# A change to a kernel

A Trainium2 kernel in raw Bass. Each change is traced through the code before it is run; then its result is given, and at the end why.

## The inputs

From the reference program:

~~~python
D_MODEL = 1024
BATCH = 1
SEQ = 1024
DEPTH = 1
HEAD_DIM = 128
ATTN_GROUPS = ((128, 1), (512, 4), (2048, 16))
N_GROUPS = 3
HEADS_PER_GROUP = 4
ATTN_QKV_W = N_GROUPS * HEADS_PER_GROUP * HEAD_DIM
ATTN_OUT = HEADS_PER_GROUP * HEAD_DIM
CONV_CH = 512
CONV_WIDTH = 31
N_MEM = 256
N_XHEADS = 4
XATTN_W = N_XHEADS * HEAD_DIM
N_BRANCH = 3
D_FF = 2816
FFN_CONV_WIDTH = 3
N_BUCKETS = 32
MAX_DISTANCE = 2048
N_REL_HEADS = N_GROUPS * HEADS_PER_GROUP
RMS_EPS = 1e-6
LN_EPS = 1e-5
N_IN = 3 * ATTN_QKV_W + 2 * CONV_CH + XATTN_W + N_BRANCH * D_MODEL
IN_SPLITS = (ATTN_QKV_W, 2 * ATTN_QKV_W, 3 * ATTN_QKV_W,
             3 * ATTN_QKV_W + CONV_CH, 3 * ATTN_QKV_W + 2 * CONV_CH,
             3 * ATTN_QKV_W + 2 * CONV_CH + XATTN_W)
kernel_name = "hybrid_gated_dilated_conformer_block"
_drawn_inputs = setup_inputs
def setup_inputs(seed: int = 0) -> dict:
    key = jax.random.key(seed)
    ks = iter(jax.random.split(key, 32))
    nrm = lambda shape, scale: scale * jax.random.normal(next(ks), shape, jnp.float32)
    L = DEPTH
    return {
        "x": nrm((BATCH, SEQ, D_MODEL), 1.0),
        "mem": nrm((BATCH, N_MEM, D_MODEL), 1.0),
        "rel_bias_table": nrm((N_BUCKETS, N_REL_HEADS), 0.2),
        "attn_norm_w": 1.0 + nrm((L, D_MODEL), 0.02),
        "w_in": nrm((L, D_MODEL, N_IN), D_MODEL ** -0.5),
        "b_gate": nrm((L, N_BRANCH * D_MODEL), 0.02),
        "q_norm_w": 1.0 + nrm((L, N_GROUPS, HEAD_DIM), 0.02),
        "k_norm_w": 1.0 + nrm((L, N_GROUPS, HEAD_DIM), 0.02),
        "w_attn_o": nrm((L, ATTN_OUT, D_MODEL), ATTN_OUT ** -0.5),
        "conv_dw_w": nrm((L, CONV_WIDTH, CONV_CH), CONV_WIDTH ** -0.5),
        "conv_dw_b": nrm((L, CONV_CH), 0.02),
        "conv_ln_w": 1.0 + nrm((L, CONV_CH), 0.02),
        "conv_ln_b": nrm((L, CONV_CH), 0.02),
        "w_conv_o": nrm((L, CONV_CH, D_MODEL), CONV_CH ** -0.5),
        "mem_norm_w": 1.0 + nrm((L, D_MODEL), 0.02),
        "w_mem_kv": nrm((L, D_MODEL, 2 * XATTN_W), D_MODEL ** -0.5),
        "xq_norm_w": 1.0 + nrm((L, HEAD_DIM), 0.02),
        "xk_norm_w": 1.0 + nrm((L, HEAD_DIM), 0.02),
        "w_cross_o": nrm((L, XATTN_W, D_MODEL), XATTN_W ** -0.5),
        "w_out": nrm((L, D_MODEL, D_MODEL), D_MODEL ** -0.5),
        "ffn_norm_w": 1.0 + nrm((L, D_MODEL), 0.02),
        "w_up": nrm((L, D_MODEL, 2 * D_FF), D_MODEL ** -0.5),
        "ffn_conv_w": nrm((L, FFN_CONV_WIDTH, 2 * D_FF), FFN_CONV_WIDTH ** -0.5),
        "ffn_conv_b": nrm((L, 2 * D_FF), 0.02),
        "w_down": nrm((L, D_FF, D_MODEL), D_FF ** -0.5),
    }
def setup_inputs(seed=0):
    import zlib
    import numpy as np
    out = dict(_drawn_inputs(seed))
    spreads = {}
    factors = {'rel_bias_table': 4.21,
     'attn_norm_w': 6.904,
     'b_gate': 8.0,
     'q_norm_w': 8.0,
     'k_norm_w': 8.0,
     'conv_dw_b': 22.068,
     'conv_ln_w': 33.485,
     'conv_ln_b': 35.491,
     'mem_norm_w': 8.0,
     'xq_norm_w': 8.0,
     'xk_norm_w': 8.0,
     'ffn_norm_w': 15.25,
     'ffn_conv_b': 15.006}
    for name, (base, spread) in spreads.items():
        noise = np.random.default_rng([zlib.crc32(name.encode()), seed]).standard_normal(out[name].shape)
        drawn = base * np.exp(spread * noise) if base else spread * noise
        out[name] = __import__('jax').numpy.asarray(drawn.astype(out[name].dtype))
    for name, factor in factors.items():
        out[name] = (out[name] * factor).astype(out[name].dtype)
    return out
~~~

## The kernel

This version passes the check below. Parts that the changes do not touch are left out, as marked.

~~~python
import math
from contextlib import ExitStack
import numpy as np
import concourse.bass as bass
from concourse import mybir
F32 = mybir.dt.float32
F32R = mybir.dt.float32r
ALU = mybir.AluOpType
ACT = mybir.ActivationFunctionType
AX = mybir.AxisListType
P = 128
S = 1024
D = 1024
NT = S // P
KT = D // P
CW = 512
# ... lines 17 to 24 left out
FT = CONV_CH // P
# ... lines 26 to 28 left out
NU = D_FF // P
# ... lines 30 to 44 left out
V_DW_B = V_XK + 1
# ... lines 46 to 85 left out
def build(nc, x, mem, rel_bias_table, attn_norm_w, w_in, b_gate, q_norm_w, k_norm_w, w_attn_o, conv_dw_w,
# ... lines 87 to 93 left out
    with ctx:
        bottom = (nc.sbuf_base + 63) // 64 * 64
        def at(name, offset, shape, dt=F32):
            return nc.alloc_sbuf_tensor_at(name, [P] + shape, dt, offset=bottom + offset)
        slot_bytes = CW * 4
        stage = at("stage", 0, [RING, CW])
        whi = at("whi", RING * slot_bytes, [RING, CW], F32R)
        wlo = at("wlo", 2 * RING * slot_bytes, [RING, CW], F32R)
        ACTS = 3 * RING * slot_bytes
        act_hi = at("act_hi", ACTS, [KT, S], F32R)
        act_lo = at("act_lo", ACTS + KT * S * 4, [KT, S], F32R)
        SMALL = ACTS + 2 * KT * S * 4
# ... lines 106 to 119 left out
        FREE = (STATS + 536 + 511) // 512 * 512
# ... lines 121 to 124 left out
        group_out = [nc.dram_tensor(f"group_out{g}", (S, NH * HD + 2 * NH), F32).ap() for g in range(NG)]
        h_dram = nc.dram_tensor("h_scratch", (S, D), F32).ap()
# ... lines 127 to 129 left out
        w_hi = sem("w_hi")
# ... lines 131 to 141 left out
        def split_lo(dve, turn, pos):
            dve.wait_ge(w_hi, RING * turn + pos + 1)
            nc.vector.tensor_tensor(wlo[:, pos, :], stage[:, pos, :], whi[:, pos, :].bitcast(F32),
                              ALU.subtract).then_inc(w_lo[pos % 2], 1)
# ... lines 146 to 163 left out
        for b, gate in enumerate((2, 1, 0)):
# ... lines 165 to 181 left out
        def token_gemm(pe, index, turn, lhs, first, last, between=None):
            if index >= 2:
                pe.wait_ge(gemm_freed, index - 1)
            for k in range(KT):
# ... lines 186 to 190 left out
                elif k == KT - 1:
# ... lines 192 to 194 left out
        def wait_gemm(eng, index):
# ... lines 196 to 201 left out
            elif chunk == BASE_GLU // RING:
# ... lines 203 to 227 left out
        class Rows:
            def __init__(self, before, rows, junk, tiles, batch, wcol, hi, lo, stat=0, banks=lambda b: (4, 5, 6, 7)):
                self.rows, self.junk, self.tiles, self.batch, self.wcol = rows, junk, tiles, batch, wcol
                self.hi, self.lo, self.stat, self.banks = hi, lo, stat, banks
# ... lines 232 to 243 left out
        def rows_pool(pool, r, b):
            s = slice(r.stat + b * r.batch, r.stat + (b + 1) * r.batch)
            pool.wait_ge(row_ss, r.tile0 + (b + 1) * r.batch)
            nc.gpsimd.tensor_scalar(row_meansq[:, s], row_sumsq[:, s], 1.0 / D, RMS_EPS, ALU.mult,
                                    ALU.add).then_inc(row_ms, 1)
# ... lines 249 to 266 left out
        def rows_parts(r, b, which):
            for k in which:
# ... lines 269 to 271 left out
                yield n, w, psum[:, r.bank(b, k), 0:r.batch * P], r.hi[:, k, cols], r.lo[:, k, cols]
        def rows_act_hi(act, r, b, which=range(KT)):
            for n, w, src, hi, _ in rows_parts(r, b, which):
                act.wait_ge(row_tr, n + 1)
                nc.scalar.activation(hi, src, ACT.Copy, scale=w).then_inc(row_hi, 1)
        def rows_dve_lo(dve, r, b, which=range(KT)):
            for n, w, src, hi, lo in rows_parts(r, b, which):
                dve.wait_ge(row_hi, n + 1)
                nc.vector.scalar_tensor_tensor(lo, src, w, hi.bitcast(F32), ALU.mult,
                                               ALU.subtract).then_inc(row_lo, 1)
# ... lines 282 to 296 left out
        new_kv = [at("new_" + name, FREE + 74752 + i * 4096, shape, F32R) for i, (name, shape) in enumerate(MEM_KV)]
# ... lines 298 to 365 left out
        def norm_dve_sum(dve, n, sq):
            dve.wait_ge(hn_sq, n + 1)
            nc.vector.tensor_reduce(sumsq[:, 0:NH], sq[:].rearrange("p (h d) -> p h d", h=NH), AX.X,
                                    ALU.add).then_inc(hn_ss, 1)
        def norm_pool(pool, n):
            pool.wait_ge(hn_ss, n + 1)
            nc.gpsimd.tensor_scalar(meansq[:, 0:NH], sumsq[:, 0:NH], 1.0 / HD, RMS_EPS, ALU.mult,
                                    ALU.add).then_inc(hn_ms, 1)
# ... lines 374 to 392 left out
        def norm_act_hi(act, n, wcol, hi, free=None):
# ... lines 394 to 396 left out
            nc.scalar.activation(hi, bank2_heads, ACT.Copy, scale=vecs[:, wcol:wcol + 1]).then_inc(hn_hi, 1)
        def norm_dve_lo(dve, n, wcol, hi, lo):
            dve.wait_ge(hn_hi, n + 1)
            nc.vector.scalar_tensor_tensor(lo, bank2_heads, vecs[:, wcol:wcol + 1], hi.bitcast(F32), ALU.mult,
                                           ALU.subtract).then_inc(hn_lo, 1)
        def values_hi(act, n, index, hi):
            wait_gemm(act, index)
            nc.scalar.copy(hi, psum[:, index % 2, :]).then_inc(v_hi_done, 1)
        def values_lo(dve, n, index, hi, lo):
            dve.wait_ge(v_hi_done, n + 1)
            nc.vector.tensor_tensor(lo, psum[:, index % 2, :], hi.bitcast(F32), ALU.subtract).then_inc(gemm_freed, 1)
# ... lines 408 to 531 left out
        off = FREE
        kT = [at("k_hi", off, [NH, S], F32R), at("k_lo", off + 16384, [NH, S], F32R)]
        vT = [at("v_hi", off + 32768, [NT, CW], F32R), at("v_lo", off + 49152, [NT, CW], F32R)]
        bact = [at("bact_hi", FREE, [FT, S], F32R), at("bact_lo", FREE + 16384, [FT, S], F32R)]
        mkT = [at("mk_hi", FREE + 32768, [NH, N_MEM], F32R), at("mk_lo", FREE + 36864, [NH, N_MEM], F32R)]
        mv = [at("mv_hi", FREE + 40960, [MT, CW], F32R), at("mv_lo", FREE + 45056, [MT, CW], F32R)]
        off += 65536
        sq = at("sq", off, [CW])
        qn = at("qn", off + 2048, [CW])
        qT = [at("q_hi", off + 4096, [NH, P], F32R), at("q_lo", off + 6144, [NH, P], F32R)]
        sc = at("sc", off + 8192, [NH, 2 * P])
        hankel = at("hankel", off + 8192, [NH, 2 * P])
        pt = [at("pt_hi", off + 12288, [2 * NH * P], F32R), at("pt_lo", off + 16384, [2 * NH * P], F32R)]
        bias = at("bias", off + 20480, [NH, 2 * P])
        ob = at("ob", off + 24576, [2, CW])
        merged = at("merged", FREE + 32768, [KT, S])
# ... lines 548 to 550 left out
        X_ROWS = FREE + 65536 + FT * (S + 32) * 4 + 2 * S * 4
        x_sq = at("x_sq", X_ROWS, [CW])
        x_qn = at("x_qn", X_ROWS + 2048, [CW])
        glu_sig = at("glu_sig", FREE, [FT, S])
# ... lines 555 to 600 left out
        def feature_half(pe, bank, slots, acts, f, half, first, last, done, between=None):
            for k, s in enumerate(slots):
# ... lines 603 to 611 left out
                elif half == 1 and k == len(slots) - 1:
# ... lines 613 to 615 left out
        def wait_feature(eng, done, n):
# ... lines 617 to 619 left out
            elif chunk == 0:
# ... lines 621 to 625 left out
        def gate_features(pe, before, slots, step=None, start=0):
            for f in range(start, 4):
# ... lines 628 to 630 left out
                for half in range(2):
                    feature_half(pe, n % 2 * 2, slots, act_pair, f, half, f == 0 and half == 0,
                                 f == 3 and half == 1, gate_done,
                                 step and (lambda k, base=(2 * f + half) * KT: step(base + k)))
# ... lines 635 to 643 left out
        u = at("u", FREE + 65536, [FT, S + 32])
        acc = at("acc", FREE + 65536 + FT * (S + 32) * 4, [S])
# ... lines 646 to 651 left out
        acc_odd = at("acc_odd", FREE + 65536 + FT * (S + 32) * 4 + 4096, [S])
        conv_taps = [[(f, tap) for tap in reversed(range(CONV_W))] for f in range(FT)]
        def in_turn(a, b):
            return [step for pair in zip(a, b) for step in pair]
# ... lines 656 to 663 left out
        def conv_step(dve, n):
            f, tap = conv_list[n]
            w, total, src = conv_weight(f, tap), conv_sum[f], u[:, f, tap:tap + S]
            if tap < CONV_W - 1 and (f, tap + 1) in conv_list:
                dve.wait_ge(conv_done, conv_list.index((f, tap + 1)) + 1)
            if tap == CONV_W - 1:
# ... lines 670 to 675 left out
                step = nc.vector.tensor_scalar(total, src, w, vecs[:, V_DW_B + f:V_DW_B + f + 1], ALU.mult, ALU.add)
            else:
                step = nc.vector.scalar_tensor_tensor(u[:, f, 0:S] if tap == 0 else total, src, w, total,
                                                      ALU.mult, ALU.add)
            step.then_inc(conv_done, 1)
        conv_steps = iter(range(N_CONV))
        def conv(dve, count):
            for _, n in zip(range(count), conv_steps):
# ... lines 684 to 850 left out
        def tiles_dve(dve, part, free_time):
            first, end = part[0], part[-1] + 1
            for i in range(first, end + 4):
# ... lines 854 to 876 left out
                if tl:
# ... lines 878 to 881 left out
                    if tl.kind == "Q":
# ... lines 883 to 887 left out
                        nc.vector.tensor_tensor(src, heads_scores[:, :, 0:tl.width], bias[:, :, 2 * P - tl.width:],
                                                ALU.add).then_inc(s_read, 1)
# ... lines 890 to 896 left out
                if tl:
                    c = NH * tl.width
                    dve.wait_ge(pt_hi_done, tl.a + 1)
                    nc.vector.tensor_tensor(tl.pt[1][:, 0:c], banks(5)[:, 0:c], tl.pt[0][:, 0:c].bitcast(F32),
                                            ALU.subtract).then_inc(pt_lo_done, 1)
# ... lines 902 to 906 left out
                if tl:
                    dve.wait_ge(b_hi, tl.t + 1)
                    nc.vector.tensor_tensor(bact_tile(1, tl.t), bank_channels(7), bact_tile(0, tl.t).bitcast(F32),
                                            ALU.subtract).then_inc(b_lo, 1)
# ... lines 911 to 945 left out
        def glu_stage():
# ... lines 947 to 967 left out
            def vector(dve):
# ... lines 969 to 971 left out
                for f in range(4):
# ... lines 973 to 976 left out
                    nc.vector.tensor_tensor(u[:, f, PAD:PAD + S], banks(4 + f % 2 * 2), glu_sig[:, f, :],
# ... lines 978 to 1004 left out
        gbuf = at("gbuf", FREE + 65536, [4, S])
        off = FREE + 65536 + FT * (S + 32) * 4
        nrm = at("nrm", off, [CW])
        swz = at("swz", off + 2048, [2, FT, P])
        grp = at("grp", FREE + 65536 + 16384, [2, NG, CW])
        gstat = at("gstat", FREE + 65536 + 3 * S * 4, [NG, NT, 2 * NH])
        c_low, c_total, c_recip = (at(name, FREE + 65536 + 3 * S * 4 + 768 + i * 128, [NT, NH])
                                   for i, name in enumerate(("c_low", "c_total", "c_recip")))
        c_shift, c_exp, c_le, c_f = (at(name, FREE + 65536 + 3 * S * 4 + 1152 + i * 384, [NG, NT, NH])
                                     for i, name in enumerate(("c_shift", "c_exp", "c_le", "c_f")))
# ... lines 1015 to 1050 left out
        def channels_norm_dve(dve, q):
# ... lines 1052 to 1057 left out
            if q >= 2:
                t = q - 2
                dve.wait_ge(b_hi, NT + t + 1)
                nc.vector.tensor_tensor(bact_tile(1, t), swz[:, t % 2], bact_tile(0, t).bitcast(F32),
                                        ALU.subtract).then_inc(b_lo, 1)
            if q < NT:
# ... lines 1064 to 1066 left out
                nc.vector.tensor_scalar(nrm[:], psum[:, 4 + q % 2, :], m[:, 0:1], m[:, 3:4], ALU.subtract,
                                        ALU.mult).then_inc(ln_normed, 1)
        def channels_norm_pool(pool, q):
            if q < NT:
                m = moments[:, q % 2, :]
                pool.wait_ge(ln_aggr, q + 1)
                nc.gpsimd.tensor_scalar(m[:, 2:3], m[:, 1:2], 1.0, LN_EPS, ALU.mult, ALU.add).then_inc(ln_eps, 1)
# ... lines 1074 to 1103 left out
        def group_weights_dve(dve):
            def chained(ins, n):
                ins.then_inc(cmb_step, 1)
# ... lines 1107 to 1113 left out
            for g in range(NG):
                last = nc.vector.tensor_tensor(c_shift[:, g], c_low[:], neg[:, g], ALU.subtract)
# ... lines 1116 to 1120 left out
            chained(nc.vector.tensor_tensor(c_total[:], c_le[:, 0], c_le[:, 1], ALU.add), 4)
            chained(nc.vector.tensor_tensor(c_total[:], c_total[:], c_le[:, 2], ALU.add), 5)
# ... lines 1123 to 1126 left out
        def groups_mean_dve(dve, q):
# ... lines 1128 to 1130 left out
            if q < NT:
                dve.wait_ge(cmb_first, q + 1)
                mean = grp[:, q % 2, 0, :]
                for g in (1, 2):
                    if g == 2:
                        dve.wait_ge(cmb_part, q + 1)
                    for h in range(NH):
                        cols = slice(h * HD, (h + 1) * HD)
                        last = nc.vector.scalar_tensor_tensor(mean[:, cols], grp[:, q % 2, g, cols],
                                                              c_f[:, g, q, h:h + 1], mean[:, cols], ALU.mult, ALU.add)
                    last.then_inc(cmb_part if g == 1 else cmb_done, 1)
            if 1 <= q <= NT:
                t = q - 1
                dve.wait_ge(b_hi, 2 * NT + t + 1)
                nc.vector.tensor_tensor(bact_tile(1, t), bank_channels(4 + t % 2), bact_tile(0, t).bitcast(F32),
                                        ALU.subtract).then_inc(b_lo, 1)
# ... lines 1147 to 1188 left out
        def merged_lo(dve, ks):
            for k in ks:
                dve.wait_ge(m_hi, k + 1)
                nc.vector.tensor_tensor(act_lo[:, k, :], merged[:, k, :], act_hi[:, k, :].bitcast(F32),
                                        ALU.subtract).then_inc(m_lo, 1)
# ... lines 1194 to 1198 left out
        def branch_stage(b, gate):
# ... lines 1200 to 1204 left out
            def quarters(a):
                return a.rearrange("p (a c) -> p a c", c=S // 4)
# ... lines 1207 to 1230 left out
            def gate_sigmoid(act, f):
# ... lines 1232 to 1235 left out
                elif b == 0 and f < 4:
# ... lines 1237 to 1267 left out
            def gpsimd(pool):
                for q in range(NT):
                    prep_pool(pool, q)
                if b == 2:
                    for f in POOL_SUMS:
                        pool.wait_ge(prod_done, before + f + 1)
                        nc.gpsimd.tensor_tensor(merged[:, f, :], merged[:, f, :], gbuf[:, f % 4, :],
                                                ALU.add).then_inc(sum_done, 1)
            def branch_product(dve, f):
# ... lines 1277 to 1280 left out
                if b >= 1 and not (b == 2 and f in POOL_SUMS):
# ... lines 1282 to 1284 left out
                    nc.vector.tensor_tensor(quarters(merged[:, f, :]), quarters(merged[:, f, :]), sig_at(f),
                                            ALU.add).then_inc(sum_done, 1)
            def vector(dve):
                for q in range(PREP_STEPS):
                    prep_dve(dve, q)
                if b == 0:
                    conv(dve, CONV_GATES[0])
                split_range(dve, split_lo, 8, 16)
                for f in range(0, 4):
                    if f == 3:
                        split_range(dve, split_lo, 16, 20)
                    branch_product(dve, f)
                    if b == 0:
                        conv(dve, CONV_VALUES)
                if b == 0:
                    conv(dve, CONV_GATES[1])
                split_range(dve, split_lo, 20, 28)
                for f in range(4, KT):
                    if f == KT - 1:
                        if b == 0:
                            conv(dve, N_CONV)
                        split_range(dve, split_lo, 28, 31)
                    branch_product(dve, f)
                    if f == KT - 1:
                        if b == 2:
                            merged_lo(dve, [KT - 2])
                        split_range(dve, split_lo, 31, 32)
                    if b == 0 and f < KT - 1:
                        conv(dve, CONV_VALUES)
                    if b == 2:
                        merged_lo(dve, range(2 * f - 8, 2 * f - 6) if f < KT - 1 else [KT - 1])
            return sync, tensor, scalar, gpsimd, vector
        h_rows = at("h_rows", FREE, [NT, D])
        H_BATCH = 2
        HB = H_BATCH * P
        h_batches = range(NT // H_BATCH)
        res_loaded = [[sem(f"res_loaded{j}{b}") for b in h_batches] for j in range(2)]
        h_stored = [sem(f"h_stored{b}") for b in h_batches]
        turn_o = BASE_WOUT // RING
        io = 2 * MT + N_TILES
        hr = Rows(xr, h_rows, banks(4), NT, H_BATCH, V_FFN_NORM, act_hi, act_lo)
        T_DOWN = BASE_DOWN // RING
# ... lines 1327 to 1344 stand in the diff
        g_buf = [at(f"g_buf{par}", FREE + 8192 + par * 4096, [S]) for par in range(2)]
        value = at("value", FREE + 16384, [S])
        s1, q1, q2 = (at(name, FREE + 24576 + i * 2048, [CW]) for i, name in enumerate(("s1", "q1", "q2")))
        gated_dram = nc.dram_tensor("gated_scratch", (NU * P, S), F32).ap()
        BANK_A, BANK_B, BANK_E = (0, 4), (1, 5), (2, 3)
        H_LAST_BANKS = (2, 3, 6, 7)
        h_last = [sem("h_last_act"), sem("h_last_dve")]
        h_raw = sem("h_raw")
        t_sum = sem("t_sum")
        t_hi = sem("t_hi")
        t_lo = sem("t_lo")
        up_p = {i: sem(f"up_p{i}") for i in range(1, 8)}
        up_hi = {i: sem(f"up_hi{i}") for i in range(1, 8)}
        up_lo = {i: sem(f"up_lo{i}") for i in range(1, 8)}
        up_sum = sem("up_sum")
        raw_loaded = [sem("raw_loaded_even"), sem("raw_loaded_odd")]
        s1_done = sem("s1_done")
        q1_done = sem("q1_done")
        q2_done = sem("q2_done")
        c11_done = sem("c11_done")
        c12_done = sem("c12_done")
        c21_done = sem("c21_done")
        c22_done = sem("c22_done")
        base_g = sem("base_g")
        base_v = sem("base_v")
        tap_g = sem("tap_g")
        tap_v = sem("tap_v")
        silu_done = sem("silu_done")
        gated_done = sem("gated_done")
        gated_stored = [sem("gated_stored_even"), sem("gated_stored_odd")]
        gated_loaded = [sem("gated_loaded_even"), sem("gated_loaded_odd")]
        wait_met = sem("wait_met")
        def met(act):
            act.sem_inc(wait_met, 1)
        def h_pe_bank(pe, b, k):
            n = b * KT + k
            if n >= 4:
                pe.wait_ge(h_raw, n - 3)
# ... lines 1383 to 1407 left out
        def h_act_hi(act, which):
            for n in which:
# ... lines 1410 to 1412 left out
                else:
                    for part in h_last:
                        act.wait_ge(part, HALF_K)
                nc.scalar.copy(act_hi[:, k, h_cols(b)], xt[b][:, k, :]).then_inc(row_hi, 1)
        def h_dve_lo(dve, which):
            for n in which:
                b, k = H_PARTS[n]
                dve.wait_ge(row_hi, hr.bank0 + n + 1)
                nc.vector.tensor_tensor(act_lo[:, k, h_cols(b)], xt[b][:, k, :], act_hi[:, k, h_cols(b)].bitcast(F32),
                                        ALU.subtract).then_inc(row_lo, 1)
# ... lines 1423 to 1433 left out
        def t_dve_sum(dve, i, q):
            near, far = xt[q], xt[q + 2]
            if i == 1:
                if q == 0:
                    dve.wait_ge(h_raw, 3 * KT)
                else:
                    for part in h_last:
                        dve.wait_ge(part, HALF_K)
                a, b = far[:, K1, :], near[:, K1, :]
            elif i == 2:
                dve.wait_ge(t_sum, T_SUMS.index((1, q)) + 1)
                a, b = far[:, K2, :], t_raw(1, q)
            elif i == 3:
                a, b = far[:, K2, :], far[:, K1, :]
            else:
                dve.wait_ge(t_sum, T_SUMS.index((2, q)) + 1)
                a, b = xt[q][:, K2, :], t_raw(2, q)
            nc.vector.tensor_tensor(t_raw(i, q), a, b, ALU.subtract).then_inc(t_sum, 1)
        def t_act_hi(act, which):
            for i, q in which:
                act.wait_ge(t_sum, T_SUMS.index((i, q)) + 1)
                if i in (3, 4):
                    act.wait_ge(w_freed, BASE_DOWN)
                nc.scalar.copy(t_half(i, 0, q), t_raw(i, q)).then_inc(t_hi, 1)
        def t_dve_lo(dve, which):
            for i, q in which:
                dve.wait_ge(t_hi, T_HALVES.index((i, q)) + 1)
                nc.vector.tensor_tensor(t_half(i, 1, q), t_raw(i, q), t_half(i, 0, q).bitcast(F32),
                                        ALU.subtract).then_inc(t_lo, 1)
        def up_param(base, kind, U):
            col = base + kind * NU + U
            return vecs[:, bass.ds(col, 1)]
        up_cols = w_up.rearrange("(k p) (h c) -> p h k c", p=P, h=2)
        def up_load(sp, U, par):
            if not (isinstance(U, int) and U < 2):
                sp.wait_ge(up_lo[4], U - 1)
            if isinstance(U, int) and U == 2:
                for i in (1, 2):
                    sp.wait_ge(up_p[i], 2)
            for kind in range(2):
                sp.dma_start(u_raw[par][:, kind], up_cols[:, kind, :, bass.ds(U * P, P)]).then_inc(raw_loaded[par], 16)
        S_OF = {5: 0, 6: 1, 7: 2, 3: 3}
        def up_block(par, i):
# ... lines 1477 to 1483 stand in the diff
            first = isinstance(U, int) and U == 0
            if i in S_OF:
                act.wait_ge(up_sum, 4 * U + S_OF[i] + 1)
            else:
                act.wait_ge(raw_loaded[par], 32 * half_U + 32)
            if ahead:
                for n in range(1, 8):
                    act.wait_ge(up_lo[n], 1)
            elif not first:
                act.wait_ge(up_p[i], U)
            nc.scalar.copy(up_slot(i, 0, ahead), up_source(par, i)).then_inc(up_hi[i], 1)
        def up_dve_lo(dve, U, par, i, ahead=False):
            dve.wait_ge(up_hi[i], U + 1)
            nc.vector.tensor_tensor(up_slot(i, 1, ahead), up_source(par, i), up_slot(i, 0, ahead).bitcast(F32),
                                    ALU.subtract).then_inc(up_lo[i], 1)
        def up_dve_sum(dve, U, half_U, par, s):
            value_low = u_raw[par][:, 0, K1, :]
            if not (isinstance(U, int) and U == 0):
                dve.wait_ge(up_lo[(5, 6, 7, 3)[s]], U)
                if s < 2:
# ... lines 1504 to 1518 stand in the diff
            act.wait_ge(up_p[1], U + 1)
            if not first:
                act.wait_ge(c11_done, U)
            nc.scalar.copy(s1[:], psum[:, BANK_A[par], :]).then_inc(s1_done, 1)
        def up_q1(act, U, par):
            first = isinstance(U, int) and U == 0
            act.wait_ge(up_p[6], U + 1)
            if not first:
                act.wait_ge(c21_done, U)
            nc.scalar.copy(q1[:], psum[:, BANK_A[par], :]).then_inc(q1_done, 1)
        def up_q2(act, U, par):
            first = isinstance(U, int) and U == 0
            act.wait_ge(up_p[5], U + 1)
            if not first:
                act.wait_ge(c22_done, U)
            nc.scalar.copy(q2[:], psum[:, BANK_A[par], :]).then_inc(q2_done, 1)
        def up_c12(act, U, par):
            act.wait_ge(up_p[3], U + 1)
            nc.scalar.copy(yg[:, N2], psum[:, BANK_A[par], :]).then_inc(c12_done, 1)
        def up_c11(dve, U, par):
            dve.wait_ge(up_p[2], U + 1)
            dve.wait_ge(s1_done, U + 1)
            if not (isinstance(U, int) and U == 0):
                dve.wait_ge(tap_g, 2 * U)
            nc.vector.tensor_tensor(yg[:, N1], psum[:, BANK_B[par], :], s1[:], ALU.add).then_inc(c11_done, 1)
        def up_c22(dve, U, par):
            dve.wait_ge(up_p[7], U + 1)
            dve.wait_ge(q2_done, U + 1)
            if not (isinstance(U, int) and U == 0):
                dve.wait_ge(tap_v, 2 * U)
            nc.vector.tensor_tensor(yv[:, N2], psum[:, BANK_E[par], :], q2[:], ALU.add).then_inc(c22_done, 1)
        def up_c21(dve, U, par):
            dve.wait_ge(up_p[4], U + 1)
            nc.vector.tensor_tensor(yv[:, N1], psum[:, BANK_E[par], :], q1[:], ALU.add).then_inc(c21_done, 1)
        def up_base(act, kind, U, half_U, par):
            if kind:
                act.wait_ge(c11_done, U + 1)
                act.wait_ge(c12_done, U + 1)
# ... lines 1557 to 1566 left out
        def up_taps(dve, kind, U, par):
# ... lines 1568 to 1570 left out
            nc.vector.scalar_tensor_tensor(dst[:, 1:], src[:, 0:S - 1], up_param(V_FW + 2 * NU, kind, U), dst[:, 1:],
                                           ALU.mult, ALU.add).then_inc(tap, 1)
            dve.wait_ge(tap, 2 * U + 1)
            nc.vector.scalar_tensor_tensor(dst[:, 2:], src[:, 0:S - 2], up_param(V_FW, kind, U), dst[:, 2:],
                                           ALU.mult, ALU.add).then_inc(tap, 1)
# ... lines 1576 to 1579 left out
        def up_product(dve, U, par):
            dve.wait_ge(silu_done, U + 1)
            dve.wait_ge(tap_v, 2 * U + 2)
            nc.vector.scalar_tensor_tensor(g_buf[par][:], value[:], up_param(V_FB, 0, U), g_buf[par][:], ALU.add,
# ... lines 1584 to 1587 left out
        def up_mul(pe, U, par, i, ahead=False, between=None):
            pe.wait_ge(up_lo[i], U + 1)
            bank = (BANK_B if i == 2 else BANK_E if i in (7, 4) else BANK_A)[par]
            for k in range(HALF_K):
                mm = three(pe, psum[:, bank, :], [up_slot(i, part, ahead)[:, k, :] for part in range(2)],
                           [half[:, k, :] for half in moving[i]], k == 0 and i in (1, 2, 7), k == HALF_K - 1)
                if k == HALF_K - 1:
                    mm.then_inc(up_p[i], 1)
                if between:
                    between(k)
        def up_pe_1(pe, U, par, ahead=False, between=None):
# ... lines 1599 to 1601 left out
        def up_pe_2(pe, U, par, ahead=False, between=None):
# ... lines 1603 to 1615 left out
        def up_pe_3(pe, U, par):
            pe.wait_ge(q2_done, U + 1)
            up_mul(pe, U, par, 3)
        def up_pe_4(pe, U, par):
            pe.wait_ge(c22_done, U + 1)
            up_mul(pe, U, par, 4)
        def w_out_stage():
            def sync(sp):
                wait_feature(sp, val_done, 3 + 3 * KT)
                for j in range(2):
                    for b in h_batches:
                        rows, cols = slice(b * H_BATCH, (b + 1) * H_BATCH), slice(j * CW, (j + 1) * CW)
                        sp.dma_start(h_rows[:, rows, cols], x.rearrange("(t p) d -> p t d", p=P)[:, rows, cols]
                                     ).then_inc(res_loaded[j][b], 16)
                sp.wait_ge(m_lo, KT)
                up_load(sp, 0, 0)
                load_turns(sp, turn_o + 1, turn_o + 2)
                up_load(sp, 1, 1)
            def tensor(pe):
                pe.wait_ge(sig_done, 4 + 3 * KT)
                for j in range(2):
                    for t in range(NT):
                        tile = act_tile(slice(t * P, (t + 1) * P))
                        between = None
                        if j == 0 and t == 0:
                            def lhs(k, tile=tile):
                                pe.wait_ge(m_lo, k + 1)
                                return tile(k)
                        else:
                            lhs = tile
                        if j == 1 and t in (4, 5):
                            b = t - 4
                            pe.wait_ge(row_scaled, hr.tile0 + (b + 1) * H_BATCH)
                            between = lambda k: h_pe_bank(pe, b, k)
                        if j == 1 and t == 7:
                            def between(k):
                                if k == 0:
                                    pe.wait_ge(row_scaled, hr.tile0 + 3 * H_BATCH)
# ... lines 1654 to 1664 stand in the diff
                    if t == NT - 1:
                        h_act_raw(act, 2)
# ... lines 1667 to 1672 stand in the diff
                h_act_hi(act, [4])
            def gpsimd(pool):
                for b in h_batches:
                    rows_pool(pool, hr, b)
            def vector(dve):
# ... lines 1678 to 1694 stand in the diff
                            splits_dve(dve, turn_o + 1)
                        n = io + j * NT + t
                        cols = slice(j * CW, (j + 1) * CW)
                        wait_gemm(dve, n)
                        if t % H_BATCH == 0:
# ... lines 1700 to 1706 stand in the diff
                            scale((2, 3, 5).index(t))
                t_dve_sum(dve, 1, 0)
                t_dve_sum(dve, 2, 0)
                scale(3)
                t_dve_sum(dve, 3, 0)
# ... lines 1712 to 1721 stand in the diff
        gs_lo_done = sem("gs_lo_done")
        hres_loaded = sem("hres_loaded")
        down_done = sem("down_done")
        out_ready = sem("out_ready")
        out_stored = sem("out_stored")
        LO0, FREED0 = 4 * T_DOWN, BASE_DOWN
        N_LATE = NU - FIRST_K
        def down_split(act, half_m, pos, k, n):
            act.wait_ge(w_freed, 2 * half_m + (pos - 1 + FREED0))
            if n == 0:
                act.wait_ge(gated_loaded[pos], 16 * half_m + 16)
            met(act)
            nc.scalar.copy(gs[0][pos][:], gated[:, k, :]).then_inc(gs_hi_done, 1)
            act.wait_ge(w_loaded[pos], 16 * half_m + 16 * (T_DOWN + 1))
            nc.scalar.copy(d_hi[:, pos, :], d_stage[:, pos, :]).then_inc(w_hi, 1)
        def first_split(act, pos):
            act.wait_ge(up_p[7], NU)
            act.wait_ge(gated_loaded[pos], 16)
            nc.scalar.copy(gs[0][pos][:], gated[:, FIRST_K + pos, :]).then_inc(gs_hi_done, 1)
            act.wait_ge(w_loaded[pos], 16 * (T_DOWN + 1))
            nc.scalar.copy(d_hi[:, pos, :], d_stage[:, pos, :]).then_inc(w_hi, 1)
        def down_lows(dve, half_m, pos, k):
            dve.wait_ge(gs_hi_done, 2 * half_m + (pos + 1))
            nc.vector.tensor_tensor(gs[1][pos][:], gated[:, k, :], gs[0][pos][:].bitcast(F32),
                                    ALU.subtract).then_inc(gs_lo_done, 1)
            dve.wait_ge(w_hi, 2 * half_m + (FREED0 + pos + 1))
            nc.vector.tensor_tensor(d_lo[:, pos, :], d_stage[:, pos, :], d_hi[:, pos, :].bitcast(F32),
                                    ALU.subtract).then_inc(w_lo[pos], 1)
        def up_stage():
            LAST = NU - 1
            def sync(sp):
                up_load(sp, 2, 0)
                with sp.Fori(0, NU // 2 - 2) as cc:
                    for par in range(2):
                        up_load(sp, 2 * cc + (3 + par), 1 - par)
                        up_store(sp, 2 * cc + par, par)
                up_load(sp, NU - 1, 1)
                for U in range(NU - 4, NU - 1):
# ... lines 1760 to 1802 left out
            def pair_act(act, U, half_U, half_next, par):
# ... lines 1804 to 1806 left out
                if not start:
                    up_act_hi(act, U, half_U, par, 3)
                    up_act_hi(act, U, half_U, par, 4)
                    if not last:
                        up_act_hi(act, U + 1, half_next, np, 1)
# ... lines 1812 to 1814 left out
                if not last:
                    up_act_hi(act, U + 1, half_next, np, 6)
                    up_act_hi(act, U + 1, half_next, np, 7)
                    if not start:
                        up_act_hi(act, U + 1, half_next, np, 2)
                up_q2(act, U, par)
                if not last:
                    up_act_hi(act, U + 1, half_next, np, 5)
# ... lines 1823 to 1832 left out
                t_act_hi(act, T_HALVES[1:3])
                up_s1(act, 0, 0)
                t_act_hi(act, T_HALVES[3:6])
                h_act_hi(act, [5])
                t_act_hi(act, T_HALVES[6:8])
                for U in range(3):
                    pair_act(act, U, U // 2, (U + 1) // 2, U % 2)
                with act.Fori(1, NU // 2 - 1) as cc:
                    for i in range(2):
                        pair_act(act, 2 * cc + (1 + i), cc + i, cc + 1, 1 - i)
                pair_act(act, LAST, LAST // 2, None, 1)
                up_silu(act, LAST, 1)
            def gpsimd(pool):
                pass
            def pair_dve(dve, U, half_next, par):
                np = 1 - par
                start = isinstance(U, int) and U == 0
                last = isinstance(U, int) and U == LAST
                up_c11(dve, U, par)
                if not last and not start:
                    for n in range(3):
                        up_dve_sum(dve, U + 1, half_next, np, n)
                if not start:
                    up_dve_lo(dve, U, par, 3)
                if not last and not start:
                    up_dve_sum(dve, U + 1, half_next, np, 3)
                if not start:
                    up_dve_lo(dve, U, par, 4)
                    if not last:
                        up_dve_lo(dve, U + 1, np, 1)
                    up_taps(dve, 0, U - 1, np)
                    up_product(dve, U - 1, np)
                if not last:
                    up_dve_lo(dve, U + 1, np, 6)
                    up_dve_lo(dve, U + 1, np, 7)
                up_c22(dve, U, par)
                if not last:
                    if not start:
# ... lines 1871 to 1876 stand in the diff
                up_c21(dve, U, par)
            def vector(dve):
                for k in (2, 3, 6, 7):
                    h_last_dve(dve, k)
                t_dve_sum(dve, 1, 1)
                t_dve_sum(dve, 2, 1)
                t_dve_lo(dve, T_HALVES[0:1])
                t_dve_sum(dve, 3, 1)
                t_dve_lo(dve, T_HALVES[1:2])
                t_dve_lo(dve, T_HALVES[3:5])
                t_dve_lo(dve, T_HALVES[2:3])
                t_dve_lo(dve, T_HALVES[5:6])
                h_dve_lo(dve, [4, 5])
                t_dve_sum(dve, 4, 0)
                t_dve_sum(dve, 4, 1)
                t_dve_lo(dve, T_HALVES[6:8])
                dve.wait_ge(t_lo, len(T_LOWS))
                for U in range(3):
                    pair_dve(dve, U, (U + 1) // 2, U % 2)
                with dve.Fori(1, NU // 2 - 1) as cc:
                    for i in range(2):
                        pair_dve(dve, 2 * cc + (1 + i), cc + 1, 1 - i)
                pair_dve(dve, LAST, None, 1)
                up_taps(dve, 0, LAST, 1)
                up_product(dve, LAST, 1)
            return sync, tensor, scalar, gpsimd, vector
        def down_stage():
            def piece_k(i):
                return i + FIRST_K if i < N_LATE else i - N_LATE
            def sync(sp):
                def load_piece(m, pos, k, n, first=False):
                    if not first:
                        sp.wait_ge(w_lo[pos], m + LO0)
                    sp.dma_start(d_stage[:, pos, :], w_down[bass.ds(k * P, P), n * CW:(n + 1) * CW]
                                 ).then_inc(w_loaded[pos], 16)
                def load_gated(i):
                    k = piece_k(i)
                    if i >= 2:
# ... lines 1915 to 1925 left out
                sp.wait_ge(up_p[6], NU)
                for pos in range(2):
                    load_piece(0, pos, piece_k(pos), 0, True)
                sp.wait_ge(up_p[4], NU)
# ... lines 1930 to 1950 left out
            def tensor(pe):
                def piece_products(half_m, pos, start, stop, n):
# ... lines 1953 to 1955 left out
                    for t in (0, 1, 2, 6, 7, 5, 4, 3) if first else range(NT):
# ... lines 1957 to 1965 left out
                        mm = three(pe, psum[:, t, :], (gs[0][pos][:, tok], gs[1][pos][:, tok]),
                                   (d_hi[:, pos, :], d_lo[:, pos, :]), start, stop)
# ... lines 1968 to 1994 left out
            def vector(dve):
                def finish_columns(n):
                    dve.wait_ge(hres_loaded, 16 * NT)
                    for t in range(NT):
# ... lines 1999 to 2003 left out
                        nc.vector.tensor_tensor(cols, psum[:, t, :], cols, ALU.add).then_inc(out_ready, 1)
# ... lines 2005 to 2022 left out
        stages = [memory_stage(), attention_stage(), glu_stage(), cross_stage()] + [branch_stage(b, gate) for b, gate in enumerate((2, 1, 0))]
        stages += [w_out_stage(), up_stage(), down_stage()]
        with nc.Block() as block:
            @block.sync
            def _(sp):
                for sync, _, _, _, _ in stages:
                    sync(sp)
            @block.tensor
            def _(pe):
                for _, tensor, _, _, _ in stages:
                    tensor(pe)
            @block.scalar
            def _(act):
                for _, _, scalar, _, _ in stages:
                    scalar(act)
            @block.gpsimd
            def _(pool):
                for _, _, _, gpsimd, _ in stages:
                    gpsimd(pool)
            @block.vector
            def _(dve):
                for _, _, _, _, vector in stages:
# ... lines 2045 to 2048 left out
def kernel(**inputs):
# ... lines 2050 to 2061 left out
    result = nc.dram_tensor("out_0", (1, S, D), _mybir.dt.float32, kind="ExternalOutput").ap()
# ... lines 2063 to 2065 left out
~~~

## The check

Each version is built for the chip and then run in the instruction-level simulator with its race detector on. The run must end, and the outputs must be finite and agree with the reference within bounds. A version can fail by a data race, a semaphore race, a deadlock, NaN or inf, wrong values, a read of memory that it has not written, or a refusal by the build. The simulator fills memory that was never written with NaN and refuses most reads of bytes that still belong to an earlier tile.

## Change 1, to the kernel above

~~~diff
--- before.py
+++ after.py
@@ -1327,18 +1327,20 @@
         HALF_K = KT // 2
         xt = [at(f"xt{b}", FREE + off, [KT, HB]) for b, off in enumerate((86016, 0, 8192, 16384))]
         T_BYTES = HALF_K * CW * 4
-        t2, t3, t4 = ([at(f"t{n}_{part}", (2 * i + j) * T_BYTES, [HALF_K, CW], F32R)
-                       for j, part in enumerate(("hi", "lo"))] for i, n in enumerate((2, 3, 4)))
+        U_W = FREE + 32768
+        t2, t3, t4 = ([at(f"t{n}_{part}", off + j * T_BYTES, [HALF_K, CW], F32R)
+                       for j, part in enumerate(("hi", "lo"))]
+                      for n, off in ((2, U_W + 36864), (3, 2 * T_BYTES), (4, 4 * T_BYTES)))
         t1_raw = at("t1_raw", ACTS + KT * S * 4, [KT, S])
         K1, K2 = slice(0, HALF_K), slice(HALF_K, KT)
         N1, N2 = slice(0, CW), slice(CW, S)
         b11, t1, b21, b22 = ([act_hi[:, k, n], act_lo[:, k, n]] for k, n in ((K1, N1), (K1, N2), (K2, N1), (K2, N2)))
         moving = {1: b11, 2: b21, 3: b22, 4: t4, 5: t1, 6: t2, 7: t3}
-        U_W = FREE + 32768
         u_raw = [at(f"u_raw{par}", U_W + par * 8192, [2, KT, P]) for par in range(2)]
-        u_hi = at("u_hi", U_W + 16384, [7, HALF_K, P], F32R)
-        u_lo = at("u_lo", U_W + 16384 + 14336, [7, HALF_K, P], F32R)
-        u_sums = at("u_sums", U_W + 45056, [4, HALF_K, P])
+        u_hi = at("u_hi", 0, [7, HALF_K, P], F32R)
+        u_lo = at("u_lo", U_W + 16384, [7, HALF_K, P], F32R)
+        u_sums = [at(f"u_sum{i}", off, [HALF_K, P]) for i, off in
+                  enumerate((U_W + 30720, U_W + 32768, U_W + 34816, 14336))]
         u_next = [at("u_next_hi", U_W, [2, HALF_K, P], F32R), at("u_next_lo", U_W + 4096, [2, HALF_K, P], F32R)]
         yg = at("yg", FREE, [S])
         yv = at("yv", FREE + 4096, [S])
@@ -1477,7 +1479,7 @@
             kind, k = {1: (1, K1), 2: (1, K2), 4: (0, K2)}[i]
             return u_raw[par][:, kind, k, :]
         def up_source(par, i):
-            return u_sums[:, S_OF[i]] if i in S_OF else up_block(par, i)
+            return u_sums[S_OF[i]][:] if i in S_OF else up_block(par, i)
         def up_slot(i, part, ahead=False):
             return u_next[part][:, i - 1] if ahead else (u_hi, u_lo)[part][:, i - 1]
         def up_act_hi(act, U, half_U, par, i, ahead=False):
@@ -1504,15 +1506,15 @@
                     dve.wait_ge(up_sum, 4 * U + (-2 if s == 0 else 0))
             if s == 0:
                 dve.wait_ge(raw_loaded[par], 32 * half_U + 32)
-                ins = nc.vector.tensor_tensor(u_sums[:, 0], value_low, up_block(par, 4), ALU.add)
+                ins = nc.vector.tensor_tensor(u_sums[0][:], value_low, up_block(par, 4), ALU.add)
             elif s == 1:
                 dve.wait_ge(up_sum, 4 * U + 1)
-                ins = nc.vector.tensor_tensor(u_sums[:, 1], u_sums[:, 0], up_block(par, 1), ALU.subtract)
+                ins = nc.vector.tensor_tensor(u_sums[1][:], u_sums[0][:], up_block(par, 1), ALU.subtract)
             elif s == 2:
-                ins = nc.vector.tensor_tensor(u_sums[:, 2], up_block(par, 1), value_low, ALU.subtract)
+                ins = nc.vector.tensor_tensor(u_sums[2][:], up_block(par, 1), value_low, ALU.subtract)
             else:
                 dve.wait_ge(up_sum, 4 * U + 2)
-                ins = nc.vector.tensor_tensor(u_sums[:, 3], up_block(par, 2), u_sums[:, 1], ALU.subtract)
+                ins = nc.vector.tensor_tensor(u_sums[3][:], up_block(par, 2), u_sums[1][:], ALU.subtract)
             ins.then_inc(up_sum, 1)
         def up_s1(act, U, par):
             first = isinstance(U, int) and U == 0
@@ -1654,11 +1656,7 @@
                                 h_pe_bank(pe, 2, k)
                         token_gemm(pe, io + j * NT + t, turn_o + j, lhs, t == 0, t == NT - 1, between)
             def scalar(act):
-                for i in (1, 2, 6, 7, 5, 3, 4):
-                    up_act_hi(act, 0, 0, 0, i)
                 splits_act(act, turn_o + 1)
-                for i in (1, 2):
-                    up_act_hi(act, 1, 0, 1, i, True)
                 for t in range(NT):
                     if t in (4, 5):
                         h_act_raw(act, t - 4)
@@ -1667,6 +1665,12 @@
                     act.wait_ge(gemm_freed, io + NT + t + 1)
                     act.dma_start(h_dram[t * P:(t + 1) * P, :], h_rows[:, t, :]).then_inc(h_stored[t // H_BATCH], 16)
                     rows_act_squares(act, hr, [t], lambda e, t: None)
+                    if t in (1, 2):
+                        for i in ((1, 2, 6), (7, 5, 3, 4))[t - 1]:
+                            up_act_hi(act, 0, 0, 0, i)
+                    if t == 3:
+                        for i in (1, 2):
+                            up_act_hi(act, 1, 0, 1, i, True)
                     if t in (4, 5):
                         h_act_hi(act, range(2 * t - 8, 2 * t - 6))
                 t_act_hi(act, T_HALVES[0:1])
@@ -1678,17 +1682,16 @@
                 def scale(b):
                     dve.wait_ge(h_stored[b], 16 * H_BATCH)
                     rows_dve_scale(dve, hr, b)
-                def first_pairs(step):
-                    if step in (2, 3):
-                        for s in (0, 1) if step == 2 else (2, 3):
-                            up_dve_sum(dve, 0, 0, 0, s)
-                    elif step in (4, 5, 6, 7):
-                        for i in ((1, 2), (6, 7), (5, 3), (4,))[step - 4]:
+                def first_pairs(t):
+                    if t in (0, 6):
+                        for n in range(4):
+                            up_dve_sum(dve, t // 6, 0, t // 6, n)
+                    if t in (1, 2):
+                        for i in ((1, 2, 6), (7, 5, 3, 4))[t - 1]:
                             up_dve_lo(dve, 0, 0, i)
-                    elif step in (NT, NT + 1):
-                        up_dve_lo(dve, 1, 1, step - NT + 1, True)
-                        for s in (0, 1) if step == NT else (2, 3):
-                            up_dve_sum(dve, 1, 0, 1, s)
+                    if t == 3:
+                        for i in (1, 2):
+                            up_dve_lo(dve, 1, 1, i, True)
                 for j in range(2):
                     for t in range(NT):
                         if t == NT - 1 and j == 0:
@@ -1700,7 +1703,8 @@
                             dve.wait_ge(res_loaded[j][t // H_BATCH], 16)
                         nc.vector.tensor_tensor(h_rows[:, t, cols], psum[:, n % 2, :], h_rows[:, t, cols],
                                                 ALU.add).then_inc(gemm_freed, 1)
-                        first_pairs(NT * j + t)
+                        if j == 1:
+                            first_pairs(t)
                         if j == 1 and t in (4, 5):
                             h_dve_lo(dve, range(2 * t - 8, 2 * t - 6))
                         if j == 1 and t in (2, 3, 5):
@@ -1712,10 +1716,10 @@
             return sync, tensor, scalar, gpsimd, vector
         FIRST_K = 8
         gated = at("gated", FREE, [NU, S])
-        d_stage = at("d_stage", 0, [2, CW])
-        d_hi = at("d_hi", 2 * slot_bytes, [2, CW], F32R)
+        d_stage = at("d_stage", U_W + 36864, [2, CW])
+        d_hi = at("d_hi", 0, [2, CW], F32R)
         d_lo = at("d_lo", 4 * slot_bytes, [2, CW], F32R)
-        gs = [[at(f"gs_{part}{pos}", (6 + 4 * i + 2 * pos) * slot_bytes, [S], F32R) for pos in range(2)]
+        gs = [[at(f"gs_{part}{pos}", (8 + 4 * i + 2 * pos) * slot_bytes, [S], F32R) for pos in range(2)]
               for i, part in enumerate(("hi", "lo"))]
         h_res = at("h_res", ACTS + S * 4, [NT, D])
         gs_hi_done = sem("gs_hi_done")
@@ -1871,6 +1875,7 @@
                         up_dve_lo(dve, U + 1, np, 2)
                     up_dve_lo(dve, U + 1, np, 5)
                 else:
+                    dve.wait_ge(up_p[5], NU)
                     for pos in range(2):
                         down_lows(dve, 0, pos, FIRST_K + pos)
                 up_taps(dve, 1, U, par)
~~~

### Trace

1. The diff, in order.
- Layout: `t2` moves from offset 0 to `U_W + 36864`. `t3` and `t4` stay at 16384 and 32768. `u_hi` moves to 0 and `u_lo` to `U_W + 16384`. `u_sums` becomes four tensors, at `U_W + 30720`, `+32768`, `+34816` and at 14336.
- `up_source` and `up_dve_sum`: indexing only.
- `w_out_stage` scalar: the U=0 high copies go from before `splits_act(act, turn_o + 1)` to t = 1, 2 of the second column half; the ahead copies of U=1 go to t = 3.
- `w_out_stage` vector: sums of U=0 at t = 0, lows at t = 1, 2, ahead lows at t = 3, sums of U=1 at t = 6, all with j = 1.
- Down stage: `d_stage` moves from 0 to `U_W + 36864`, `d_hi` from 4096 to 0, `gs` from slots 6.. to slots 8... `d_lo` stays at 8192.
- `pair_dve`, last trip: a new `dve.wait_ge(up_p[5], NU)`.

2. Byte map. `slot_bytes` is 2048. The RING line is left out; the unchanged `t3` at 16384 and `t4` at 32768, and splits in groups of eight, fit RING = 8. Then `stage` is 0..16384, `whi` ..32768, `wlo` ..49152. One [HALF_K, P] tile is 4*128*4 = 2048 bytes. `u_hi` takes 7*2048 = 14336, so 0..14336, and `u_sum3` takes 14336..16384. Relative to U_W: `u_raw` 0..16384, `u_lo` 16384..30720, sums 30720..36864, `t2` 36864..53248. U_W + 53248 is FREE + 86016, where `xt[0]` starts. These active tensors tile exactly.

3. Can `u_hi` overwrite `stage` while turn_o+1 is still being split? ACT's first write comes at t = 1 after `act.wait_ge(gemm_freed, io + NT + t + 1)`. That increment follows DVE's `wait_gemm`, which follows PE products using the low halves of turn_o+1. Those lows wait `w_hi` and read `stage`, so both splitters are finished. `load_turns(sp, turn_o + 1, turn_o + 2)` is the last load printed for the ring. Closed.

4. Can `u_sum3` at 14336 hit ring slot 7 at t = 0? DVE runs `first_pairs(0)` after its wait on the j = 1, t = 0 product, which accumulates all eight k and therefore needs slot 7 split. The same chain orders it.

5. Are `merged` bytes still live? `merged` is FREE+32768..65536, that is U_W..U_W+32768. `u_raw` loads follow `sp.wait_ge(m_lo, KT)`. `u_lo` and the sums are written after j = 1 products, later than all `m_lo`. The `gbuf` part beneath `u_sum1`, `u_sum2` and `t2` was consumed by the sums into `merged` before `merged` was complete. Closed.

6. Does the new placement in the loop deadlock? At t = 0 DVE makes sums with `up_sum` 1..4, needing only `raw_loaded[0] >= 32`. SP issues that before the turn_o+1 load. At t = 1 DVE increments `gemm_freed` before waiting `up_hi` for 1, 2, 6; ACT waits exactly that count, stores, squares and copies. At t = 2 the set is 7, 5, 3, 4, and `scale(0)` comes after the lows. At t = 3 ACT waits `up_lo[n] >= 1` for all seven, supplied by t = 2. No cycle.

7. `u_next` covers U_W..U_W+8192, which is `u_raw[0]`. The ahead copy waits for all seven lows of U=0; the sums, highs and lows that read `u_raw[0]` precede them. At t = 6 `up_dve_sum(dve, 1, 0, 1, n)` waits `up_lo[(5, 6, 7, 3)[s]] >= 1`, so the old sums have been read by both engines. Closed.

8. The up to down transition. `d_hi` at 0..4096 covers `u_hi` blocks 1 and 2; `first_split` waits `up_p[7] >= NU`. `d_lo` at 8192..12288 covers `u_hi` blocks 5 and 6; the new wait on `up_p[5]` is there for this, and product 6 precedes the `q1` use. `gs` is now 16384..32768, which is `t3`, read by product 7, and `first_split` waits on that product. `d_stage` covers the start of `t2`, read by product 6, and SP has `sp.wait_ge(up_p[6], NU)` before `load_piece`. The handover from the up tensors closes, as far as the printed lines go.

9. What else lives at the new `d_stage` during the down stage? `gated = at("gated", FREE, [NU, S])`, with NU = 2816/128 = 22, takes 22*4096 = 90112 bytes: FREE..FREE+90112. `d_stage` starts at U_W + 36864 = FREE + 69632, and [2, 512] fp32 takes 4096 bytes: FREE+69632..FREE+73728. Since 69632 / 4096 = 17, `d_stage` is exactly `gated[:, 17, :]`; `d_stage[:, 0]` is its first 512 columns and `d_stage[:, 1]` its last 512. At the old offset 0 they were disjoint.

10. Is row 17 really used? `piece_k(i)` returns i + 8 for i < N_LATE = 14, so k runs 8..21, then 0..7. Row 17 is piece 9, in the middle. `down_split` copies `gated[:, k, :]` into `gs`, and `down_lows` subtracts from it again. In the same pieces `d_stage[:, pos, :]` is loaded from `w_down` and read by ACT and DVE. For n = 1 the activations are read again without a reload, since the `gated_loaded` wait is only under `n == 0`; the row would have to survive the whole stage.

11. Does something order the two writers? `load_piece` waits only `w_lo[pos]`, the low split of that position's previous weight piece, then starts its DMA. It has no wait on `gated_loaded`. The other writer is the load of gated row 17 by `load_gated(9)`; its waits are among the lines left out. For the weight load of piece 9, the previous low at pos 1 belongs to piece 7, which says nothing about row 17 having landed. On the other side, `d_stage[:, 0]` holds piece 8 and then 10, loaded and read on the other position's counters. For safety a wait would have to hold each `load_piece` until row 17 had been loaded and consumed, and none is printed in `load_piece`. Being on one SP queue does not help: the Trainium skill's DMA page says two DMAs through the same queue are not ordered in their writes, only the completion semaphore orders them.

12. Could unseen waits in `load_gated` rescue it? A wait before the row 17 load could order it after earlier weight reads, but the weight load issued next into the same bytes still waits only `w_lo`. For piece 9, its weight DMA must land before the low split that needs it, while row 17 must also be present for the `gs` copy and subtraction of that piece; both contents need bytes of FREE+71680..73728. Even fully serialised, row 17 would be lost before its n = 1 use, giving wrong values on a chip.

13. Forecast. The ring, `merged`, `u_next` and loop placement hazards close. The fault is `d_stage` lying on `gated[:, 17, :]`. It is wrong on every schedule; its first form should be overlapping DMA writes, or a DMA write against an ACT or DVE read, with nothing ordering them, which the race detector reports before outputs are compared. A refused read of bytes that belong to the other buffer is the second possibility, if hidden waits happen to serialise the accesses.

Verdict before the run: it fails with a data race (chance of passing: 4 in 100).

### Result

The version failed with a data race.

~~~text
RaceCondition: Single-core race (core 0)
WRITE(gated_158) without proper synchronization with prior op READ(d_stage_159) which is Activation instruction #1147, but this WRITE is only synchronized with Activation instructions through #1146. The current op is SDMA packets on HWDGE queue of SP (qSPDynamicHW) engines 0,1,2,3,4,5,6,7,8,9,10,11,12,13,14,15 (#359 on engine 0).
Prior Instruction I-11219 : ACT TensorCopy wait:S[w_loaded1]>=R[Activation_tmp_11200] out=[dt.float32r@d_hi_160_set+512:[[1024, 128], [1, 512]]] in=[dt.float32@d_stage_159_set+512:[[1024, 128], [1, 512]]]  update:S[w_hi]++1
Current Instruction I-787 :  SP DMACopy wait:S[gated_stored_odd]>=144 out=[dt.float32@gated_158_set+17408:[[22528, 128], [1, 1024]]] in=[dt.float32@gated_scratch_set+2228224:[[1024, 128], [1, 1024]]] queue=qSPDynamicHW mode=Copy oob_is_err=True cce_op=AluOpType.bypass single_packet=False ant_dge_precooked=True  update:S[gated_loaded_odd]+=16
~~~

## Trying a fix

Step 9 found this. DMA I-787 writes `gated_158` at element 17408 = 17 × 1024, row 17, while Activation #1147 may still be reading `d_stage_159`+512, its last 512 columns; only #1146 is covered. `d_stage` needs bytes past FREE+90112, free by `up_p[6]`.

~~~diff
--- before.py
+++ after.py
@@ -1717,5 +1717,5 @@
         FIRST_K = 8
         gated = at("gated", FREE, [NU, S])
-        d_stage = at("d_stage", U_W + 36864, [2, CW])
+        d_stage = at("d_stage", FREE + NU * S * 4, [2, CW])
         d_hi = at("d_hi", 0, [2, CW], F32R)
         d_lo = at("d_lo", 4 * slot_bytes, [2, CW], F32R)
~~~

`d_stage` now takes FREE+90112..94208, directly behind `gated` and inside the old `xt[0]`, so the space total does not grow. The reads of `xt[0]` end before DVE's first up pair, which the existing `up_p[6] >= NU` wait follows. The run had already passed the handover. What remains is a left-out tensor there, or a fault in the pieces after row 17; both look unlikely. Chance of passing: 91 in 100.

The patched version passed the check.

The pass confirms the cause and cures it: the buffers share no byte, no wait was added, and only one offset of the change is given up. The patched version was not run on a chip. "`d_stage` needs bytes past FREE+90112" is too strong: 12288..16384 is free of `gated` too, with waits on `up_p[7]` and `up_lo[3]`. That every read of `xt[0]` has ended rests partly on left-out lines, `H_PARTS` among them.

## Why change 1 failed

Every write to shared bytes must be ordered behind each earlier read of them; the rule comes from the message and the code. Before the change, `d_stage` at offset 0 and `gated` at `FREE` were disjoint, so their loads needed no order between them. A chip would be harmed too: weights and gated activations overwrite each other, and row 17 is needed again for the second column half, so added waits alone would not have cured it.

The trace in hindsight. The forecast was right. Steps 9 and 10 decided it and hold. Step 2 inferred RING = 8 because its line is left out, and steps 3, 8 and 11 rested partly on omitted lines. Step 11 goes too far where it would hold each `load_piece` until row 17 had been consumed: a weight piece that is read before the load of row 17 could instead be ordered ahead of that load. The result settles the doubt in steps 11 and 12 about hidden waits in `load_gated`: they do not cover the read of `d_stage`. The pair is the last one that step 13 listed, a DMA write against an ACT read. The loss of row 17 named in step 12 was never seen, since the run stopped at the race; the patched version does not have that fault, since its buffers are disjoint.

To carry over. When a staging buffer is moved to a fixed offset, compare its byte range with every tensor live in the same stage as well as with those of the stage before. Here the handover from `t2` was ordered, while the range lay inside the later `gated`.
